# A change to a kernel

A Trainium2 kernel in raw Bass. Each change is traced through the code before it is run; then its result is given, and at the end why.

## The inputs

From the reference program:

~~~python
D_MODEL = 2048
BATCH = 1
SEQ = 512
DEPTH = 2
DEC_BATCH = 8
DEC_SEQ = 4
PAST_LEN = 512
PAGE_SIZE = 128
F32 = jnp.float32
GROUP_W = D_MODEL // 4
RET_HEADS = 4
RET_DV = GROUP_W // RET_HEADS
RET_DK = RET_DV // 2
RET_CHUNK = 128
SB_HEADS = 4
SB_HD = GROUP_W // SB_HEADS
SB_BLOCK = 128
DSA_HEADS = 4
DSA_HD = GROUP_W // DSA_HEADS
IDX_HEADS = 8
IDX_HD = 64
DSA_TOPK_MAX = 256
DSA_BLOCK = 128
DSA_CACHE_W = 2 * DSA_HD + IDX_HD
RW_HD = 64
RW_HEADS = GROUP_W // RW_HD
RW_DECAY_LORA = 96
RW_A_LORA = 96
SHIFT_W = 3 * GROUP_W + RW_DECAY_LORA + RW_A_LORA
RW_LN_EPS = 64e-5
NORM_EPS = 1e-6
ROPE_BASE = 10000.0
IN_COLS = sum(n for _, n in COL_SIZES)
kernel_name = 'hybrid_ret_sb_dsa_rwkv7_step'
_drawn_inputs = setup_inputs
def setup_inputs(seed: int = 0) -> dict:
    key = jax.random.key(seed)
    ks = jax.random.split(key, 24)
    n_pages = PAST_LEN // PAGE_SIZE
    n_used = DEC_BATCH * n_pages
    n_pool = n_used + max(1, n_used // 4)
    nrm = lambda k, s, sc: sc * jax.random.normal(k, s, F32)
    x_prompt = nrm(ks[0], (BATCH, SEQ, D_MODEL), 1.0)
    x_sample = nrm(ks[1], (DEC_BATCH, DEC_SEQ, D_MODEL), 1.0)
    cache_sb_kv = nrm(ks[2], (DEPTH, n_pool, PAGE_SIZE, 2, SB_HEADS, SB_HD), 1.0)
    cache_dsa = nrm(ks[3], (DEPTH, n_pool, PAGE_SIZE, DSA_CACHE_W), 1.0)
    state_ret = nrm(ks[4], (DEPTH, DEC_BATCH, RET_HEADS, RET_DK, RET_DV), 0.5)
    state_wkv = nrm(ks[5], (DEPTH, DEC_BATCH, RW_HEADS, RW_HD, RW_HD), 0.3)
    state_shift = nrm(ks[6], (DEPTH, DEC_BATCH, SHIFT_W), 1.0)
    page_table = jax.random.permutation(ks[7], n_pool)[:n_used].reshape(DEC_BATCH, n_pages).astype(jnp.int32)
    norm_g = 1.0 + nrm(ks[8], (DEPTH, D_MODEL), 0.02)
    w_in = nrm(ks[9], (DEPTH, D_MODEL, IN_COLS), D_MODEL ** -0.5)
    shift_mu = jax.random.uniform(ks[10], (DEPTH, SHIFT_W), F32)
    rw_w0 = jax.random.uniform(ks[11], (DEPTH, GROUP_W), F32, -3.0, 0.0)
    rw_w2 = nrm(ks[12], (DEPTH, RW_DECAY_LORA, GROUP_W), 0.5 * RW_DECAY_LORA ** -0.5)
    rw_a0 = nrm(ks[13], (DEPTH, GROUP_W), 0.1)
    rw_a2 = nrm(ks[14], (DEPTH, RW_A_LORA, GROUP_W), 0.5 * RW_A_LORA ** -0.5)
    rw_kk = 0.85 + nrm(ks[15], (DEPTH, GROUP_W), 0.05)
    rw_ka = 1.0 + nrm(ks[16], (DEPTH, GROUP_W), 0.05)
    rw_rk = nrm(ks[17], (DEPTH, RW_HEADS, RW_HD), 0.1)
    rw_lnx_w = 1.0 + nrm(ks[18], (DEPTH, GROUP_W), 0.02)
    rw_lnx_b = nrm(ks[19], (DEPTH, GROUP_W), 0.01)
    w_out = nrm(ks[20], (DEPTH, D_MODEL, D_MODEL), D_MODEL ** -0.5)
    final_g = 1.0 + nrm(ks[21], (D_MODEL,), 0.02)
    return {'x_prompt': x_prompt, 'x_sample': x_sample, 'cache_sb_kv': cache_sb_kv, 'cache_dsa': cache_dsa,
            'state_ret': state_ret, 'state_wkv': state_wkv, 'state_shift': state_shift, 'page_table': page_table,
            'norm_g': norm_g, 'w_in': w_in, 'shift_mu': shift_mu, 'rw_w0': rw_w0, 'rw_w2': rw_w2,
            'rw_a0': rw_a0, 'rw_a2': rw_a2, 'rw_kk': rw_kk, 'rw_ka': rw_ka, 'rw_rk': rw_rk,
            'rw_lnx_w': rw_lnx_w, 'rw_lnx_b': rw_lnx_b, 'w_out': w_out, 'final_g': final_g}
def setup_inputs(seed=0):
    import zlib
    import numpy as np
    out = dict(_drawn_inputs(seed))
    spreads = {}
    factors = {'rw_kk': 3.144, 'rw_lnx_w': 6.727, 'rw_lnx_b': 24.228, 'final_g': 7.618}
    for name, (base, spread) in spreads.items():
        noise = np.random.default_rng([zlib.crc32(name.encode()), seed]).standard_normal(out[name].shape)
        drawn = base * np.exp(spread * noise) if base else spread * noise
        out[name] = jnp.asarray(drawn.astype(out[name].dtype))
    for name, factor in factors.items():
        out[name] = (out[name] * factor).astype(out[name].dtype)
    return out
~~~

## The kernel

This version passes the check below. Parts that the changes do not touch are left out, as marked.

~~~python
from contextlib import ExitStack, contextmanager
from itertools import chain
import numpy as np
import concourse.bass as bass
from concourse import mybir
F32 = mybir.dt.float32
F32R = mybir.dt.float32r
I32 = mybir.dt.int32
ALU = mybir.AluOpType
ACT = mybir.ActivationFunctionType
AX = mybir.AxisListType
P = 128
D = 2048
KT = D // P
DEPTH = 2
NP = 512
NB = 8
DS = 4
NS = NB * DS
NT = NP + NS
QB = NP // P
TT = QB + 1
# ... lines 23 to 28 left out
LORA = 96
TOPK = 128
TOPK_S = (PAST + DS) // 4
C = 64
# ... lines 33 to 47 left out
ROW_G, ROW_W0, ROW_A0, ROW_KK, ROW_KA, ROW_RK, ROW_LNW, ROW_LNB, ROW_MU = 0, 16, 20, 24, 28, 32, 36, 40, 44
PRM_ROWS = ROW_MU + 14
def constants():
    f = np.float32
    at, parts = {}, []
    def add(name, a):
        a = np.asarray(a, f).reshape(len(a), -1)
        full = np.zeros((P, a.shape[1]), f)
        full[: len(a)] = a
        at[name] = (sum(x.shape[1] for x in parts), a.shape[1])
        parts.append(full)
# ... lines 59 to 92 left out
    row = np.arange(P) % NS
# ... lines 94 to 104 left out
AT, TABLE = constants()
KEPT = AT["chunk_in"][0]
SPREAD = AT["spread"][0]
@contextmanager
def stage(nc, signals):
    with nc.Block() as block:
        yield block
    nc.gpsimd.sem_clear(range(signals[0].num, signals[-1].num + 1))
    nc.all_engine_barrier()
class Steps:
    def __init__(self, engine, sem):
        self.engine, self.sem, self.n = engine, sem, 0
# ... lines 117 to 120 left out
    def wait(self):
        self.engine.wait_ge(self.sem, self.n)
# ... lines 123 to 125 left out
class Loads:
    def __init__(self, engine, sem):
        self.engine, self.sem, self.n = engine, sem, 0
    def __call__(self, out, in_):
        self.n += 16
        self.engine.dma_start(out, in_).then_inc(self.sem, 16)
    def wait(self):
        self.engine.wait_ge(self.sem, self.n)
def inverse_root(act, logged, x, scale=1.0, at=0):
    act.activation(x, x, ACT.Ln, scale=scale).then_inc(logged, 1)
    act.wait_ge(logged, at + 1)
    return act.activation(x, x, ACT.Exp, scale=-0.5)
def inverse_roots(act, scaled, logged, powered, x, scale=1.0):
    for i in range(4):
        act.wait_ge(scaled, 2 * i + 2)
        act.activation(x[:, i, :], x[:, i, :], ACT.Ln, scale=scale).then_inc(logged, 1)
    for i in range(4):
        act.wait_ge(logged, i + 1)
        act.activation(x[:, i, :], x[:, i, :], ACT.Exp, scale=-0.5).then_inc(powered, 1)
class Core:
    def __init__(self, tensors):
        self.consts = tensors["consts"]
        self.x_prompt = tensors["x_prompt"]
        self.x_sample = tensors["x_sample"]
# ... lines 150 to 154 left out
        self.page_table = tensors["page_table"]
        self.norm_g = tensors["norm_g"]
        self.w_in = tensors["w_in"]
        self.shift_mu = tensors["shift_mu"]
        self.rw_w0 = tensors["rw_w0"]
        self.rw_w2 = tensors["rw_w2"]
        self.rw_a0 = tensors["rw_a0"]
        self.rw_a2 = tensors["rw_a2"]
        self.rw_kk = tensors["rw_kk"]
        self.rw_ka = tensors["rw_ka"]
        self.rw_rk = tensors["rw_rk"]
        self.rw_lnx_w = tensors["rw_lnx_w"]
        self.rw_lnx_b = tensors["rw_lnx_b"]
        self.w_out = tensors["w_out"]
        self.final_g = tensors["final_g"]
        self.y_prompt = tensors["y_prompt"]
        self.y_sample = tensors["y_sample"]
# ... lines 172 to 181 left out
def scope(nc, ctx):
    def sb(name, shape, dt=F32):
        return ctx.enter_context(nc.sbuf_tensor(name, shape, dt))
# ... lines 185 to 223 stand in the diff
    return sb(f"{name}_hi", [P, KT, NT], F32R), sb(f"{name}_lo", [P, KT, NT], F32R)
def mix_rows(k):
    return k.mix_spill.rearrange("g p (i t) -> g p i t", t=NT)
RAW, RING, QUARTER = 3, 4, 4
UNITS = 16
class Stream:
    def __init__(self, k, take, w_l, tiles, source, place, due=()):
        self.k, self.w_l, self.tiles, self.place = k, w_l, tiles, place
        self.s_hi, self.s_lo = source
        self.loaded = [next(take) for _ in range(RAW)]
        self.rounded, self.parted, self.used, self.kept_a, self.kept_v = (next(take) for _ in range(5))
        self.shrunk, self.halved, self.opened, self.gated, self.spilled, self.ready = (next(take) for _ in range(6))
        self.x_arrived = [next(take) for _ in range(4)]
        self.pieces = 4 * len(tiles)
# ... lines 238 to 243 left out
        self.squares = None
        self.gate_of = {i: n for n, i in enumerate(i for i, t in enumerate(tiles) if t[2] in ("gate", "silu"))}
        self.spill_after = {i: g for g, i in enumerate(due)}
        count = [0] * RAW
        self.arrived = []
# ... lines 249 to 251 left out
    def tile_kept(self, engine, i):
        engine.wait_ge(self.kept_a, i + 1)
        engine.wait_ge(self.kept_v, i + 1)
    def product(self, i):
        return self.place(i)[:, :, 0:HALF_N]
    def pe(self, pe):
        k = self.k
        for u in range(self.pieces):
# ... lines 260 to 262 left out
            if q == 0 and i >= 2:
                if self.tiles[i - 2][2] != "add":
                    pe.wait_ge(self.kept_a, i - 1)
                pe.wait_ge(self.kept_v, i - 1)
            pe.wait_ge(self.parted, u + 1)
            for t in range(QUARTER):
                f = QUARTER * q + t
                first, last_k = f == 0, f == KT - 1
# ... lines 271 to 278 left out
    def load(self, sp, u):
        i, q = self.order[u]
        col, twice = self.tiles[i][:2]
        part = slice(QUARTER * q, QUARTER * q + QUARTER)
        dst = self.k.raw[:, u % RAW, :, :]
# ... lines 284 to 290 left out
    def load_x(self, sp, i):
        sp.dma_start(self.k.xT[:, i, :], x_rows(self.k)[:, i, :]).then_inc(self.x_arrived[i % 4], 16)
# ... lines 293 to 380 left out
            if i is not None and self.tiles[i][2] == "add":
# ... lines 382 to 393 left out
class Beside:
    def __init__(self, stream, starts):
        self.stream, self.starts = stream, starts
        self.marks = []
    def pe(self, pe, programs):
        units = self.stream.pe(pe)
        given = 0
        for start, program in zip(self.starts, programs):
            before, own = [], []
# ... lines 403 to 416 left out
        for _ in units:
            pass
    def follow(self, engine, programs, until):
        for (before, own), program in zip(self.marks, programs):
# ... lines 421 to 435 left out
def meet(engine, left, n):
    engine.drain().then_inc(left, 1)
    engine.wait_ge(left, 5 * n)
def front(nc, k, l):
    with ExitStack() as ctx:
        sb, ps = scope(nc, ctx)
        weight_buffers(k, "in", sb)
        acc = ps("acc", [P, 2, 2, 512])
        bank = ps("bank", [P, 4, 512])
        slots = lambda region, n: [region[:, NT * i:NT * i + NT] for i in range(n)]
        tiles = []
        for (col, _), out in zip(RET_TILES[0:8], slots(k.R0, 8)):
            tiles.append((col, False, "keep", out))
        for (col, _), out in zip(SB_TILES[0:12], slots(k.R1, 12)):
            tiles.append((col, False, "keep", out))
        for n, (col, _) in enumerate(RET_TILES[8:12]):
            tiles.append((col, False, "gate", k.mix[:, n, :]))
        for (col, width), out in zip(DSA_TILES[0:12], slots(k.R2, 12)):
            tiles.append((col, width == 64, "keep", out))
        for n, (col, _) in enumerate(SB_TILES[12:16]):
            tiles.append((col, False, "gate", k.mix[:, n, :]))
        for (col, _), out in zip(RW_TILES[0:14], slots(k.R0, 14)):
            tiles.append((col, False, "keep", out))
        for n, (col, _) in enumerate(DSA_TILES[12:16]):
            tiles.append((col, False, "gate", k.mix[:, n, :]))
        for (col, _), out in zip(RW_TILES[14:18], slots(k.R0, 18)[14:18]):
            tiles.append((col, False, "silu", out))
        w_l = k.w_in[bass.ds(l, 1)].rearrange("a (k p) c -> p (a k) c", p=P)
        take = iter(k.front)
        stream = Stream(k, take, w_l, tiles, [[h[:, t, :] for t in range(KT)] for h in k.h], lambda i: acc[:, i % 2], due=(23, 39, 57))
        left = next(take)
        first = k.front.index(left) + 1
        mixers = [Retention(k, l, take, stream, bank, left)]
        after = k.front.index(mixers[0].cleared) + 1
# ... lines 470 to 474 left out
        with stage(nc, k.front) as block:
            @block.tensor
            def _(pe):
                beside.pe(pe, [m.pe(pe) for m in mixers])
            @block.scalar
            def _(act):
                head.act(act)
                beside.follow(act, [m.act(act) for m in mixers], stream.act_until)
            @block.vector
            def _(dve):
                head.dve(dve)
                beside.follow(dve, [m.dve(dve) for m in mixers], stream.dve_until)
            @block.gpsimd
            def _(pool):
                beside.follow(pool, [m.pool(pool) for m in mixers], None)
            @block.sync
            def _(sp):
# ... lines 492 to 497 stand in the diff
    k.w_lo = sb(f"{name}_w_lo", [P, RING, QUARTER, P], F32R)
class Squares:
    def __init__(self, k, take, sums):
        self.k, self.sums, self.sq = k, sums, k.scratch
        self.total = k.R0[:, KT * NT:KT * NT + NT]
        self.squared, self.added, self.summed, self.logged = (next(take) for _ in range(4))
    def square(self, act, t):
        if t >= 3:
            act.wait_ge(self.added, t - 2)
        act.activation(self.sq[:, t % 2, :] if t else self.total, self.k.xT[:, t, :], ACT.Square).then_inc(self.squared, 1)
    def add(self, dve, t):
        dve.wait_ge(self.squared, t + 1)
        if t >= 2:
            dve.wait_ge(self.added, t - 1)
        dve.tensor_tensor(self.total, self.total, self.sq[:, t % 2, :], ALU.add).then_inc(self.added, 1)
    def sum(self, pe):
        k, sums = self.k, self.sums
        pe.wait_ge(self.added, KT - 1)
        pe.matmul(sums[:, 0, :], k.c("ones"), self.total[:, 0:NP], start=True, stop=True)
        pe.matmul(sums[:, 1, 0:NS], k.c("ones"), self.total[:, NP:NT], start=True, stop=True).then_inc(self.summed, 1)
    def root(self, act):
        k, sums = self.k, self.sums
        act.wait_ge(self.summed, 1)
        act.activation(k.rs[:, 0:NP], sums[:, 0, :], ACT.Ln, scale=1.0 / D, bias=k.c("eps")).then_inc(self.logged, 1)
        act.activation(k.rs[:, NP:NT], sums[:, 1, 0:NS], ACT.Ln, scale=1.0 / D, bias=k.c("eps")).then_inc(self.logged, 1)
        act.wait_ge(self.logged, 2)
        act.activation(k.rs, k.rs, ACT.Exp, scale=-0.5)
class Normalized:
    def __init__(self, k, l, take, stream, hT):
        self.k, self.l, self.stream, self.hT = k, l, stream, hT
        self.normed, self.rounded, self.prm_arrived = (next(take) for _ in range(3))
    def sp(self, sp):
        k = self.k
        sp.dma_start(k.prm[:, :], k.prm_spill[bass.ds(self.l, 1)].rearrange("a p n -> (a p) n")).then_inc(self.prm_arrived, 16)
        self.stream.sp_until(sp, 0)
    def act(self, act):
# ... lines 534 to 536 left out
        for q in range(4):
            for t in range(4 * q, 4 * q + 4):
                act.wait_ge(self.normed, t + 1)
                act.copy(k.h[0][:, t, :], self.hT[:, t, :]).then_inc(self.rounded, 1)
            if q == 0:
                stream.round_piece(act, 2)
                stream.round_piece(act, 3)
# ... lines 544 to 549 stand in the diff
        for q in range(4):
            for t in range(4 * q, 4 * q + 4):
                dve.scalar_tensor_tensor(self.hT[:, t, :], k.xT[:, t, :], k.prm[:, ROW_G + t:ROW_G + t + 1], k.rs, ALU.mult, ALU.mult).then_inc(self.normed, 1)
# ... lines 553 to 557 left out
                dve.tensor_tensor(k.h[1][:, t, :], self.hT[:, t, :], k.h[0][:, t, :], ALU.subtract).then_inc(stream.ready, 1)
            if q == 1:
# ... lines 560 to 565 stand in the diff
    k.w_lo = sb(f"{name}_w_lo", [P, RING, QUARTER, P], F32R)
class Output:
    def __init__(self, k, l, take, bank):
# ... lines 569 to 576 left out
        tiles = [(P * i, False, "add", k.xT[:, i, :]) for i in range(KT)]
        self.stream = Stream(k, take, w_l, tiles, (self.hi, self.lo), lambda i: bank[:, 2:8:5, :] if i % 2 else bank[:, 0:2, :])
        self.rounded = next(take)
        self.stream.squares = self.squares = Squares(k, take, bank[:, 3:5, :])
    def mixed(self, t):
        return self.k.mix[:, t - 12, :] if t >= 12 else self.k.mix_back[:, t, :]
    def round_mix(self, act, t):
        act.copy(self.hi[t], self.mixed(t)).then_inc(self.rounded, 1)
# ... lines 585 to 587 left out
    def pe(self, units, pe):
        for _ in units:
            pass
        self.squares.sum(pe)
    def act(self, act):
        self.stream.act_at = 3
        self.stream.act_until(act, 4 * self.stream.pieces + 16)
        self.squares.root(act)
    def dve(self, dve):
        self.stream.dve_at = 3
        self.stream.dve_until(dve, 4 * self.stream.pieces + 16)
    def sp(self, sp):
        k, stream = self.k, self.stream
        stream.sp_at = 1
        for i in range(4):
# ... lines 603 to 715 stand in the diff
    def __init__(self, k, l, take, stream, bank, left):
        self.k, self.l, self.stream, self.bank, self.left = k, l, stream, bank, left
        self.swapped, self.sined, self.cosined, self.rotated, self.decayed = (next(take) for _ in range(5))
        self.turned_v, self.turned_k, self.values, self.keys = (next(take) for _ in range(4))
        self.scored, self.masked, self.grown, self.made, self.kept, self.carried = (next(take) for _ in range(6))
        self.loaded, self.stored, self.spread, self.advanced = (next(take) for _ in range(4))
        self.squared, self.summed, self.logged, self.powered, self.cleared = (next(take) for _ in range(5))
        at = 8 * NT
# ... lines 724 to 728 left out
        self.sq = k.R0[:, at:at + 2176].rearrange("p (i t) -> p i t", t=NT)
# ... lines 730 to 735 left out
    def pe(self, pe):
        k, ft, bank = self.k, self.ft, self.bank
# ... lines 738 to 749 left out
        for a in range(TT):
            n, cols = tokens(a)
# ... lines 752 to 764 left out
        def scores(c):
# ... lines 766 to 768 left out
            for h in range(4):
                col = P * (h // 2)
# ... lines 771 to 804 left out
        for h in range(4):
            col = NS * (h // 2)
# ... lines 807 to 843 left out
        k, bank = self.k, self.bank
# ... lines 845 to 877 left out
        k, ft, bank = self.k, self.ft, self.bank
# ... lines 879 to 973 left out
    def sp(self, sp):
        k, l = self.k, self.l
        load, store = Loads(sp, self.loaded), Loads(sp, self.stored)
# ... lines 977 to 992 left out
        self.k, self.l, self.stream, self.bank, self.left = k, l, stream, bank, left
        self.turned_v, self.turned_s, self.rowed_v, self.rowed_s, self.stored = (next(take) for _ in range(5))
        self.scored, self.lowered, self.sized, self.shrunk, self.opened, self.stepped, self.logged = (next(take) for _ in range(7))
        self.weighted, self.summed_up, self.exped, self.own, self.applied, self.kept = (next(take) for _ in range(6))
        self.paged, self.turned, self.copied_v, self.copied_s, self.matched = (next(take) for _ in range(5))
        self.missed, self.summed, self.added, self.left_over, self.consumed = (next(take) for _ in range(5))
        self.loaded = [next(take) for _ in range(RING_P)]
# ... lines 1000 to 1003 left out
        self.pages = k.R0[:, 0:4096].rearrange("p (a x) -> p a x", x=512)
# ... lines 1005 to 1015 left out
        k, ft, bank, kv = self.k, self.ft, self.bank, self.kv
# ... lines 1017 to 1113 left out
        k, bank = self.k, self.bank
# ... lines 1115 to 1177 left out
        k, bank = self.k, self.bank
# ... lines 1179 to 1191 left out
            dve.tensor_tensor(g[:, 0:P], g[:, 0:P], k.c("before"), ALU.mult).then_inc(self.logged, 1)
        def add(h, b):
            u, n, x = QB * h + b, NP - P * b, self.blk(self.logs, h, b)
            dve.wait_ge(self.weighted, u + 1)
            dve.tensor_tensor(x, x, bank[:, 2, 0:n], ALU.add).then_inc(self.summed_up, 1)
# ... lines 1197 to 1251 left out
    def pool(self, pool):
        k = self.k
        pool.sem_clear(range(k.reused[0].num, k.reused[-1].num + 1))
        for h in range(4):
            pool.wait_ge(self.exped, QB * (h + 1))
            for b in range(QB):
                w = self.blk(self.logs, h, b, 0, P)
                last = pool.tensor_tensor(w, w, k.c("before"), ALU.mult)
            last.then_inc(self.own, 1)
        meet(pool, self.left, 2)
        yield
    def sp(self, sp):
        k, l = self.k, self.l
        store = Loads(sp, self.stored)
# ... lines 1266 to 1298 left out
def take_top(dve, step, rounds, top, score, work, first=0):
# ... lines 1300 to 1303 left out
RING_C = 6
class Sparse:
    def __init__(self, k, l, take, stream, bank, left):
        self.k, self.l, self.stream, self.bank, self.left = k, l, stream, bank, left
        self.turned_in, self.rowed_v, self.rowed_s, self.weighed, self.stored, self.wv_stored, self.wv_loaded = (next(take) for _ in range(7))
        self.multiplied, self.rectified, self.added, self.looked, self.biased, self.exped, self.normed = (next(take) for _ in range(7))
        self.turned, self.copied, self.applied, self.kept, self.own, self.arranged, self.wx_loaded = (next(take) for _ in range(7))
# ... lines 1311 to 1313 left out
        self.loaded = [next(take) for _ in range(RING_C)]
        self.cleared = next(take)
# ... lines 1316 to 1327 left out
        self.pages = k.R1[:, 3976:3976 + 384 * RING_C].rearrange("p (x c) -> p x c", c=384)
# ... lines 1329 to 1340 left out
        k, ft, bank, tm = self.k, self.ft, self.bank, self.tm
# ... lines 1342 to 1428 left out
        for _ in range(16):
# ... lines 1430 to 1449 left out
        k, ft, bank = self.k, self.ft, self.bank
# ... lines 1451 to 1507 left out
        act.activation(self.logit, self.logit, ACT.Exp, bias=self.small[:, 0, 0:1], accum_out=self.small[:, 0, 1:2]).then_inc(self.exped, 1)
# ... lines 1509 to 1513 left out
        k, ft, bank, tm, score, work = self.k, self.ft, self.bank, self.tm, self.score, self.work
# ... lines 1515 to 1526 left out
        def add(q, h):
            u, w = 8 * q + h, P * (q + 1)
            s, g = score[:, 0:w], tm[:, q, 320 + h:321 + h]
            dve.wait_ge(self.rectified, u + 1)
            if h == 0:
                last = dve.tensor_scalar(s, self.rel[:, u % 2, 0:w], g, None, ALU.mult)
            else:
                last = dve.scalar_tensor_tensor(s, self.rel[:, u % 2, 0:w], g, s, ALU.mult, ALU.add)
            last.then_inc(self.added, 1)
            dve.wait_ge(self.added, u + 1)
# ... lines 1537 to 1638 left out
        store, valued = Loads(sp, self.stored), Loads(sp, self.valued)
# ... lines 1640 to 1646 left out
        load = Loads(sp, self.wv_loaded)
# ... lines 1648 to 1693 left out
        self.k, self.l, self.stream, self.bank, self.left = k, l, stream, bank, left
        self.loaded, self.lora_loaded, self.stored, self.turned, self.rowed_a, self.rowed_v, self.headed = (next(take) for _ in range(7))
        self.differed, self.shifted, self.negated, self.doubled, self.opened, self.logged, self.halved = (next(take) for _ in range(7))
# ... lines 1697 to 1936 left out
    def pool(self, pool):
        meet(pool, self.left, 4)
        yield
# ... lines 1940 to 1961 left out
PAIRS = NC // 2
# ... lines 1963 to 1966 left out
class DeltaRule:
# ... lines 1968 to 2196 left out
    def act(self, act):
# ... lines 2198 to 2201 left out
        def copy(g, name, n, out=None):
            act.wait_ge(made[name], g + 1)
            act.copy(self.of(out or name, g), self.plane(n)).then_inc(kept[name], 1)
# ... lines 2205 to 2236 left out
        def square(o):
            y, sq, *_ = self.norm_parts(o)
            act.wait_ge(kept["centered"], o + 1)
            if o >= 1:
                act.wait_ge(kept["stepped_o"], o)
            act.activation(sq, y, ACT.Square).then_inc(kept["squared"], 1)
        def root(o):
            *_, sums = self.norm_parts(o)
            sq = self.norm_parts(o)[1]
            act.wait_ge(made["spread"], o + 1)
            act.activation(sq, sums, ACT.Ln, scale=1.0 / C, bias=k.c("ln_eps")).then_inc(kept["logged"], 1)
            act.wait_ge(kept["logged"], o + 1)
            act.activation(sq, sq, ACT.Exp, scale=-0.5).then_inc(kept["rooted"], 1)
# ... lines 2250 to 2292 left out
    def dve(self, dve):
# ... lines 2294 to 2298 left out
        def add(g, name, n, out, other):
            dve.wait_ge(made[name], g + 1)
            dve.tensor_tensor(self.of(out, g), self.plane(n), self.of(other, g), ALU.add).then_inc(kept[name], 1)
# ... lines 2302 to 2349 left out
        def finish(o):
            y, sq, gains, offsets, out, _ = self.norm_parts(o)
# ... lines 2352 to 2401 left out
    def pool(self, pool):
        kept = self.kept
        eye = self.mask("eye64")
        def unit(g):
            pool.wait_ge(kept["n"], g + 1)
            pool.tensor_tensor(self.of("d", g), self.of("n", g), eye, ALU.add).then_inc(kept["d1"], 1)
        unit(0)
        for g in range(1, PAIRS):
            unit(g)
        yield
    def sp(self, sp):
        k, l, samples = self.k, self.l, self.samples
        load, back, store = Loads(sp, self.loaded), Loads(sp, self.returned), Loads(sp, self.stored)
# ... lines 2415 to 2443 left out
class Samples:
    def __init__(self, k, l, sb, tmp):
        self.k, self.l, self.tmp = k, l, tmp
        self.vec = sb("rs_vec", [P, DS, 6, C])
        self.state = sb("rs_state", [P, HALF, C])
        self.mine = sb("rs_mine", [P, DS, HALF])
        self.other = sb("rs_other", [P, DS, HALF])
        self.sa = sb("rs_sa", [P, HALF])
        self.y = sb("rs_y", [P, DS, HALF])
    def load(self, load):
        for s in range(NB):
            for half in range(2):
                load(self.vec[16 * s + half:16 * s + 16:2], self.k.sample_rows.rearrange("(s t) (v h d) -> s h t v d", t=DS, v=6, h=H8)[s])
# ... lines 2457 to 2477 left out
def rwkv(nc, k, l):
    with ExitStack() as ctx:
        sb, ps = scope(nc, ctx)
# ... lines 2481 to 2483 left out
            def _(pe):
                for _ in rule.pe(pe):
                    pass
            @block.scalar
            def _(act):
                for _ in rule.act(act):
                    pass
            @block.vector
            def _(dve):
                for _ in rule.dve(dve):
                    pass
            @block.gpsimd
            def _(pool):
                for _ in rule.pool(pool):
                    pass
            @block.sync
            def _(sp):
                for _ in rule.sp(sp):
                    pass
# ... lines 2503 to 2505 left out
OUTPUTS = [("y_prompt", (1, NP, D)), ("y_sample", (NB, DS, D)),
           ("p_sb", (DEPTH, 1, NP, 2, 4, P)), ("p_dsa", (DEPTH, 1, NP, DSA_W)), ("p_ret", (DEPTH, 1, 4, 64, P)),
           ("p_wkv", (DEPTH, 1, H8, 64, 64)), ("p_shift", (DEPTH, 1, SHIFT_W)),
           ("s_sb", (DEPTH, NB, DS, 2, 4, P)), ("s_dsa", (DEPTH, NB, DS, DSA_W)), ("s_ret", (DEPTH, NB, 4, 64, P)),
           ("s_wkv", (DEPTH, NB, H8, 64, 64)), ("s_shift", (DEPTH, NB, SHIFT_W))]
FRONT_SIGNALS = 140
MIX_BACK = 203232
BOTH_AT = 84864
OUT_AT = BOTH_AT + 4 * 24 * NT
def build(nc, tensors):
# ... lines 2516 to 2522 stand in the diff
        k.prm = sb("prm", [P, PRM_ROWS])
        k.pages = sb("pages", [1, NB * PAGES], I32)
        k.scratch = sb("scratch", [P, 2, NT])
        k.mix = sb("mix", [P, 4, NT])
        k.R0 = sb("region_0", [P, R0_SIZE])
        k.xT = k.R0[:, 0:KT * NT].rearrange("p (i t) -> p i t", t=NT)
        k.rs = k.R0[:, R0_SIZE - NT:R0_SIZE]
        k.ft = k.R0[:, 0:SLOTS * NT].rearrange("p (s t) -> p s t", t=NT)
        k.prm_spill = nc.dram_tensor("prm_spill", (DEPTH, P, PRM_ROWS), F32, kind="Internal").ap()
# ... lines 2532 to 2534 left out
        k.out_tiles = nc.alloc_sbuf_tensor_at("out_tiles", [P, 12, NT], F32R, offset=OUT_AT + 8 * RING * QUARTER * P)
        k.mix_spill = nc.dram_tensor("mix_spill", (3, P, 4 * NT), F32, kind="Internal").ap()
        k.x_spill = nc.dram_tensor("x_spill", (P, KT * NT), F32, kind="Internal").ap()
# ... lines 2538 to 2564 stand in the diff
                k.both = scope(nc, layer)[0]("regions_1_2", [P, 2 * R1_SIZE])
                k.R1, k.R2 = k.both[:, 0:R1_SIZE], k.both[:, R1_SIZE:2 * R1_SIZE]
                place_d(k)
                with ExitStack() as most:
                    k.h = split_pair(scope(nc, most)[0], "h")
                    front(nc, k, l)
                rwkv(nc, k, l)
        store_y(nc, k)
def kernel(**inputs):
# ... lines 2574 to 2580 left out
    for name, a in arrays.items():
        tensors[name[3:]] = nc.dram_tensor(name, a.shape, mybir.dt.from_np(a.dtype), kind="ExternalInput").ap()
    for name, shape in OUTPUTS:
        tensors[name] = nc.dram_tensor("out_" + name, shape, F32, kind="ExternalOutput").ap()
# ... lines 2585 to 2587 left out
~~~

## The check

Each version is built for the chip and then run in the instruction-level simulator with its race detector on. The run must end, and the outputs must be finite and agree with the reference within bounds. A version can fail by a data race, a semaphore race, a deadlock, NaN or inf, wrong values, a read of memory that it has not written, or a refusal by the build. The simulator fills memory that was never written with NaN and refuses most reads of bytes that still belong to an earlier tile.

## Change 1, to the kernel above

~~~diff
--- before.py
+++ after.py
@@ -185,39 +185,6 @@
     def ps(name, shape):
         return ctx.enter_context(nc.psum_tensor(name, shape, F32))
     return sb, ps
-def turn(nc, k, name, jobs):
-    turned, kept_v, kept_s = k.signals[:3]
-    R = 4
-    with ExitStack() as ctx:
-        _, ps = scope(nc, ctx)
-        banks = ps(f"{name}_banks", [P, R, 512])
-        with stage(nc, k.signals) as block:
-            @block.tensor
-            def _(pe):
-                for n, (pieces, _) in enumerate(jobs):
-                    if n >= R:
-                        before = n - R
-                        pe.wait_ge(kept_v if before % 2 == 0 else kept_s, before // 2 + 1)
-                    at = 0
-                    for piece in pieces:
-                        rows, cols = piece.shape
-                        last = pe.transpose(banks[0:cols, n % R, at:at + rows], piece, k.c("ident")[0:rows, 0:rows])
-                        at += rows
-                    last.then_inc(turned, 1)
-            def copies(engine, copy, kept, odd):
-                for n, (_, outs) in enumerate(jobs):
-                    if n % 2 != odd:
-                        continue
-                    engine.wait_ge(turned, n + 1)
-                    for m, (view, dst) in enumerate(outs):
-                        last = copy(dst, view(banks[:, n % R, :]))
-                    last.then_inc(kept, 1)
-            @block.vector
-            def _(dve):
-                copies(dve, dve.tensor_copy, kept_v, 0)
-            @block.scalar
-            def _(act):
-                copies(act, act.copy, kept_s, 1)
 HALF_N = NT // 2
 R0_SIZE, R1_SIZE = 10368, 12 * NT
 def split_pair(sb, name):
@@ -492,6 +459,7 @@
                 head.sp(sp)
                 beside.follow(sp, [m.sp(sp) for m in mixers], stream.sp_until)
                 sp.wait_ge(stream.spilled, 16 * 3)
+                sp.wait_ge(k.x_spilled, 16)
 def weight_buffers(k, name, sb):
     k.raw = sb(f"{name}_w_raw", [P, RAW, QUARTER, P])
     k.w_hi = sb(f"{name}_w_hi", [P, RING, QUARTER, P], F32R)
@@ -544,6 +512,7 @@
                 stream.act_at = 1
             elif q < 3:
                 stream.act_until(act, 8 * q)
+        act.wait_ge(k.x_spilled, 16)
     def dve(self, dve):
         k, stream = self.k, self.stream
         dve.wait_ge(self.prm_arrived, 16)
@@ -560,6 +529,7 @@
                 stream.dve_at = 1
             if 1 <= q < 3:
                 stream.dve_until(dve, 8 * q)
+        dve.wait_ge(k.x_spilled, 16)
 def weight_buffers(k, name, sb):
     k.raw = sb(f"{name}_w_raw", [P, RAW, QUARTER, P])
     k.w_hi = sb(f"{name}_w_hi", [P, RING, QUARTER, P], F32R)
@@ -603,113 +573,259 @@
             stream.load_x(sp, i)
         stream.sp_until(sp, 4 * stream.pieces + 16)
         sp.wait_ge(stream.spilled, 16 * KT)
-def turn_x(nc, k, rows):
-    jobs = []
-    for a in range(TT):
-        n = P if a < QB else NS
-        for q in range(4):
-            jobs.append(([rows[0:n, a, P * (4 * q + i):P * (4 * q + i + 1)] for i in range(4)],
-                         [(lambda b, n=n: b[:, 0:4 * n].rearrange("p (i t) -> p i t", t=n), k.xT[:, 4 * q:4 * q + 4, a * P:a * P + n])]))
-    turn(nc, k, "xin", jobs)
-def norm(nc, k, name, gains, out):
-    with stage(nc, k.signals) as block:
-        @block.vector
-        def _(dve):
-            for t in range(KT):
-                dve.scalar_tensor_tensor(out[:, t, :], k.xT[:, t, :], gains[:, t:t + 1], k.rs, ALU.mult, ALU.mult)
-def load_parameters(nc, k):
-    with ExitStack() as ctx:
-        sb, _ = scope(nc, ctx)
-        rows = sb("prm_rows", [DEPTH * PRM_ROWS, P])
-        columns = sb("prm_columns", [P, DEPTH * PRM_ROWS])
-        loaded, cleared, stored = k.signals[:3]
-        with stage(nc, k.signals) as block:
+def x_rows(k):
+    return k.x_spill.rearrange("p (k t) -> p k t", t=NT)
+def tokens(a):
+    return (P, slice(a * P, a * P + P)) if a < QB else (NS, slice(NP, NT))
+class Parameters:
+    def __init__(self, k, take, sb, bank):
+        self.k, self.bank = k, bank
+        self.rows = sb("prm_rows", [DEPTH * PRM_ROWS, P])
+        self.columns = sb("prm_columns", [P, DEPTH * PRM_ROWS])
+        self.cleared, self.loaded, self.turned, self.kept, self.stored = (next(take) for _ in range(5))
+        self.loads = DEPTH * 12
+    def sp(self, sp):
+        k, rows = self.k, self.rows
+        sp.wait_ge(self.cleared, 1)
+        load = Loads(sp, self.loaded)
+        for l in range(DEPTH):
+            def full(row, ap, n):
+                row += PRM_ROWS * l
+                load(rows[row:row + n, :], ap[l:l + 1].rearrange("a (n p) -> (a n) p", p=P))
+            full(ROW_G, k.norm_g, KT)
+            for row, ap in ((ROW_W0, k.rw_w0), (ROW_A0, k.rw_a0), (ROW_KK, k.rw_kk), (ROW_KA, k.rw_ka),
+                            (ROW_LNW, k.rw_lnx_w), (ROW_LNB, k.rw_lnx_b)):
+                full(row, ap, 4)
+            rk = PRM_ROWS * l + ROW_RK
+            load(rows[rk:rk + 4, :], k.rw_rk[l:l + 1].rearrange("a (j h) d -> (a j) (h d)", h=2))
+            mu, at = k.shift_mu[l:l + 1], PRM_ROWS * l + ROW_MU
+            for first, col, n in ((0, 0, 4), (5, 608, 8)):
+                load(rows[at + first:at + first + n, :], mu[:, col:col + P * n].rearrange("a (n p) -> (a n) p", p=P))
+            for slot, col in ((4, 512), (13, 1632)):
+                load(rows[at + slot:at + slot + 1, 0:LORA], mu[:, col:col + LORA])
+        sp.wait_ge(self.kept, 1)
+        store = Loads(sp, self.stored)
+        for l in range(DEPTH):
+            store(k.prm_spill[l], self.columns[:, PRM_ROWS * l:PRM_ROWS * l + PRM_ROWS])
+        store.wait()
+    def pe(self, pe):
+        n = DEPTH * PRM_ROWS
+        pe.wait_ge(self.loaded, 16 * self.loads)
+        pe.transpose(self.bank[:, 0:n], self.rows[:, :], self.k.c("ident")[0:n, 0:n]).then_inc(self.turned, 1)
+    def dve(self, dve):
+        dve.wait_ge(self.turned, 1)
+        dve.tensor_copy(self.columns[:, :], self.bank[:, 0:DEPTH * PRM_ROWS]).then_inc(self.kept, 1)
+TURNS = 4 * TT
+BANKS = 4
+def job(n):
+    a, q = divmod(n, 4)
+    rows, cols = tokens(a)
+    return a, q, rows, cols
+class Beginning:
+    PARAMETERS_AT = 12
+    def __init__(self, k, take, sb, ps):
+        self.k = k
+        self.rows = sb("x_in_rows", [P, TT, D])
+        self.total = sb("x_total", [P, 2, 512])
+        self.sq = sb("x_squares", [P, 2, 512])
+        self.banks = ps("xin_banks", [P, BANKS, 512])
+        self.sums = ps("first_sums", [P, 2, 512])
+        self.eyes, self.table, self.turned, self.kept, self.squared, self.added, self.summed, self.logged = (next(take) for _ in range(8))
+        self.x_came = [next(take) for _ in range(TT)]
+    def load_x(self, act):
+        k = self.k
+        for a in range(TT):
+            n, _ = tokens(a)
+            rows = k.x_prompt[0, P * a:P * a + P, :] if a < QB else k.x_sample.rearrange("b t d -> (b t) d")
+            act.dma_start(self.rows[0:n, a, :], rows).then_inc(self.x_came[a], 16)
+        act.dma_start(k.table[:, 2 * P:KEPT], k.consts[:, 2 * P:KEPT]).then_inc(self.table, 16)
+    def place(self, a, q):
+        return self.total[:, a % 2, :] if q == 0 else self.sq[:, q % 2, :]
+    def pe(self, pe, parameters):
+        k = self.k
+        pe.wait_ge(self.eyes, 16)
+        for n in range(TURNS):
+            a, q, rows, cols = job(n)
+            if q == 0:
+                pe.wait_ge(self.x_came[a], 16)
+            if n >= BANKS:
+                pe.wait_ge(self.kept, n - BANKS + 1)
+            for i in range(4):
+                t = 4 * q + i
+                last = pe.transpose(self.banks[:, n % BANKS, rows * i:rows * i + rows], self.rows[0:rows, a, P * t:P * t + P], k.c("ident")[0:rows, 0:rows])
+            last.then_inc(self.turned, 1)
+            if n == self.PARAMETERS_AT:
+                parameters.pe(pe)
+            if q == 1 and a >= 1:
+                self.sum(pe, a - 1)
+        self.sum(pe, TT - 1)
+    def sum(self, pe, a):
+        n, _ = tokens(a)
+        out = self.sums[:, 0, P * a:P * a + P] if a < QB else self.sums[:, 1, 0:NS]
+        pe.wait_ge(self.added, 3 * a + 3)
+        for i in range(4):
+            last = pe.matmul(out, self.k.c("ones"), self.total[:, a % 2, n * i:n * i + n], start=(i == 0), stop=(i == 3))
+        last.then_inc(self.summed, 1)
+    def dve(self, dve, parameters):
+        for n in range(TURNS):
+            a, q, rows, cols = job(n)
+            dve.wait_ge(self.turned, n + 1)
+            dve.tensor_copy(self.k.xT[:, 4 * q:4 * q + 4, cols], self.banks[:, n % BANKS, 0:4 * rows].rearrange("p (i t) -> p i t", t=rows)).then_inc(self.kept, 1)
+            if n == self.PARAMETERS_AT + 1:
+                parameters.dve(dve)
+    def act(self, act):
+        k, sums = self.k, self.sums
+        for n in range(TURNS):
+            a, q, rows, cols = job(n)
+            act.wait_ge(self.kept, n + 1)
+            if q == 0 and a >= 2:
+                act.wait_ge(self.summed, a - 1)
+            if q == 3:
+                act.wait_ge(self.added, 3 * a + 1)
+            elif q >= 1 and a >= 1:
+                act.wait_ge(self.added, 3 * a)
+            act.activation(self.place(a, q)[:, 0:4 * rows].rearrange("p (i t) -> p i t", t=rows), k.xT[:, 4 * q:4 * q + 4, cols], ACT.Square).then_inc(self.squared, 1)
+        act.dma_start(x_rows(k), k.xT[:, :, :]).then_inc(k.x_spilled, 16)
+        act.wait_ge(self.table, 16)
+        act.wait_ge(self.summed, TT)
+        act.activation(k.rs[:, 0:NP], sums[:, 0, :], ACT.Ln, scale=1.0 / D, bias=k.c("eps")).then_inc(self.logged, 1)
+        act.activation(k.rs[:, NP:NT], sums[:, 1, 0:NS], ACT.Ln, scale=1.0 / D, bias=k.c("eps")).then_inc(self.logged, 1)
+        act.wait_ge(self.logged, 2)
+        act.activation(k.rs, k.rs, ACT.Exp, scale=-0.5)
+    def pool(self, pool):
+        added = 0
+        for n in range(TURNS):
+            a, q, rows, cols = job(n)
+            if q == 0:
+                continue
+            total = self.total[:, a % 2, 0:4 * rows]
+            pool.wait_ge(self.squared, n + 1)
+            if q >= 2:
+                pool.wait_ge(self.added, added)
+            pool.tensor_tensor(total, total, self.place(a, q)[:, 0:4 * rows], ALU.add).then_inc(self.added, 1)
+            added += 1
+def begin(nc, k):
+    with ExitStack() as own:
+        sb, ps = scope(nc, own)
+        take = iter(k.front)
+        x = Beginning(k, take, sb, ps)
+        parameters = Parameters(k, take, sb, ps("prm_bank", [P, 512]))
+        pages = next(take)
+        with stage(nc, k.front) as block:
+            @block.sync
+            def _(sp):
+                sp.dma_start(k.table[:, 0:2 * P], k.consts[:, 0:2 * P]).then_inc(x.eyes, 16)
+                sp.dma_start(k.pages[:, :], k.page_table.rearrange("a b -> (a b)").unsqueeze(0)).then_inc(pages, 16)
+                parameters.sp(sp)
+                sp.wait_ge(pages, 16)
+            @block.scalar
+            def _(act):
+                x.load_x(act)
+                x.act(act)
+            @block.tensor
+            def _(pe):
+                x.pe(pe, parameters)
             @block.vector
             def _(dve):
-                dve.memset(rows[:, :], 0.0).then_inc(cleared, 1)
+                dve.memset(parameters.rows[:, :], 0.0).then_inc(parameters.cleared, 1)
+                x.dve(dve, parameters)
+            @block.gpsimd
+            def _(pool):
+                x.pool(pool)
+class Ending:
+    def __init__(self, k, take, sb, ps):
+        self.k = k
+        self.gains = sb("gain_rows", [P, D])
+        self.y = sb("y", [P, TT, D])
+        self.rs = sb("token_roots", [P, TT])
+        self.banks = ps("yout_banks", [P, BANKS, 512])
+        self.root_bank = ps("root_bank", [P, 512])
+        self.gains_came, self.roots_turned, self.roots_kept, self.turned, self.kept_v, self.scaled, self.gained, self.stored = (next(take) for _ in range(8))
+        self.by_v = [n % 5 in (0, 2, 4) for n in range(TURNS)]
+    def count(self, by_v, n):
+        return sum(v == by_v for v in self.by_v[0:n])
+    def out(self, n):
+        a, q, rows, _ = job(n)
+        return self.y[0:rows, a, 512 * q:512 * q + 512]
+    def gain(self, n):
+        _, q, rows, _ = job(n)
+        return self.gains[0:rows, 512 * q:512 * q + 512]
+    def sp(self, sp):
+        k = self.k
+        sp.dma_start(self.gains[:, :], k.final_g.unsqueeze(0).to_broadcast([P, D])).then_inc(self.gains_came, 16)
+        store = Loads(sp, self.stored)
+        for a in range(TT):
+            n, _ = tokens(a)
+            sp.wait_ge(self.kept_v, self.count(True, 4 * a + 4))
+            sp.wait_ge(self.gained, self.count(False, 4 * a + 4))
+            rows = k.y_prompt[0, P * a:P * a + P, :] if a < QB else k.y_sample.rearrange("b t d -> (b t) d")
+            store(rows, self.y[0:n, a, :])
+        store.wait()
+        sp.wait_ge(self.gains_came, 16)
+    def pe(self, pe):
+        k = self.k
+        for a in range(TT):
+            rows, cols = tokens(a)
+            last = pe.transpose(self.root_bank[0:rows, 16 * a:16 * a + 16], k.rs[0:16, cols], k.c("ident")[0:16, 0:16])
+        last.then_inc(self.roots_turned, 1)
+        for n in range(TURNS):
+            a, q, rows, cols = job(n)
+            if n >= BANKS:
+                before = n - BANKS
+                if self.by_v[before]:
+                    pe.wait_ge(self.kept_v, self.count(True, before + 1))
+                else:
+                    pe.wait_ge(self.scaled, self.count(False, before + 1))
+            for i in range(4):
+                last = pe.transpose(self.banks[0:rows, n % BANKS, P * i:P * i + P], k.xT[:, 4 * q + i, cols], k.c("ident"))
+            last.then_inc(self.turned, 1)
+    def dve(self, dve):
+        roots = self.root_bank[:, 0:16 * TT].rearrange("p (a r) -> p a r", r=16)
+        dve.wait_ge(self.roots_turned, 1)
+        dve.tensor_copy(self.rs[:, 0:QB], roots[:, 0:QB, 0]).then_inc(self.roots_kept, 1)
+        dve.tensor_copy(self.rs[0:NS, QB:TT], roots[0:NS, QB:TT, 0]).then_inc(self.roots_kept, 1)
+        dve.wait_ge(self.roots_kept, 2)
+        dve.wait_ge(self.gains_came, 16)
+        for n in range(TURNS):
+            if self.by_v[n]:
+                a, _, rows, _ = job(n)
+                dve.wait_ge(self.turned, n + 1)
+                dve.scalar_tensor_tensor(self.out(n), self.banks[0:rows, n % BANKS, :], self.rs[0:rows, a:a + 1], self.gain(n), ALU.mult, ALU.mult).then_inc(self.kept_v, 1)
+    def act(self, act):
+        act.wait_ge(self.roots_kept, 2)
+        for n in range(TURNS):
+            if not self.by_v[n]:
+                a, _, rows, _ = job(n)
+                act.wait_ge(self.turned, n + 1)
+                act.activation(self.out(n), self.banks[0:rows, n % BANKS, :], ACT.Copy, scale=self.rs[0:rows, a:a + 1]).then_inc(self.scaled, 1)
+    def pool(self, pool):
+        pool.wait_ge(self.gains_came, 16)
+        done = 0
+        for n in range(TURNS):
+            if not self.by_v[n]:
+                done += 1
+                pool.wait_ge(self.scaled, done)
+                pool.tensor_tensor(self.out(n), self.out(n), self.gain(n), ALU.mult).then_inc(self.gained, 1)
+def store_y(nc, k):
+    with ExitStack() as ctx:
+        sb, ps = scope(nc, ctx)
+        end = Ending(k, iter(k.front), sb, ps)
+        with stage(nc, [k.x_spilled] + k.front) as block:
             @block.sync
             def _(sp):
-                sp.wait_ge(cleared, 1)
-                load = Loads(sp, loaded)
-                for l in range(DEPTH):
-                    def full(row, ap, n):
-                        row += PRM_ROWS * l
-                        load(rows[row:row + n, :], ap[l:l + 1].rearrange("a (n p) -> (a n) p", p=P))
-                    full(ROW_G, k.norm_g, KT)
-                    for row, ap in ((ROW_W0, k.rw_w0), (ROW_A0, k.rw_a0), (ROW_KK, k.rw_kk), (ROW_KA, k.rw_ka),
-                                    (ROW_LNW, k.rw_lnx_w), (ROW_LNB, k.rw_lnx_b)):
-                        full(row, ap, 4)
-                    rk = PRM_ROWS * l + ROW_RK
-                    load(rows[rk:rk + 4, :], k.rw_rk[l:l + 1].rearrange("a (j h) d -> (a j) (h d)", h=2))
-                    mu, at = k.shift_mu[l:l + 1], PRM_ROWS * l + ROW_MU
-                    for first, col, n in ((0, 0, 4), (5, 608, 8)):
-                        load(rows[at + first:at + first + n, :], mu[:, col:col + P * n].rearrange("a (n p) -> (a n) p", p=P))
-                    for slot, col in ((4, 512), (13, 1632)):
-                        load(rows[at + slot:at + slot + 1, 0:LORA], mu[:, col:col + LORA])
-                load.wait()
-        turn(nc, k, "prm", [([rows[:, :]], [(lambda b: b[:, 0:DEPTH * PRM_ROWS], columns[:, :])])])
-        with stage(nc, k.signals) as block:
-            @block.sync
-            def _(sp):
-                store = Loads(sp, stored)
-                for l in range(DEPTH):
-                    store(k.prm_spill[l], columns[:, PRM_ROWS * l:PRM_ROWS * l + PRM_ROWS])
-                store.wait()
-def x_rows(k):
-    return k.x_spill.rearrange("p (k t) -> p k t", t=NT)
-def store_x(nc, k):
-    stored, *rest = k.signals
-    with ExitStack() as ctx:
-        _, ps = scope(nc, ctx)
-        squares = Squares(k, iter(rest), ps("first_sums", [P, 2, 512]))
-        with stage(nc, k.signals) as block:
-            @block.sync
-            def _(sp):
-                store = Loads(sp, stored)
-                store(x_rows(k), k.xT[:, :, :])
-                store.wait()
+                end.sp(sp)
             @block.scalar
             def _(act):
-                for t in range(KT):
-                    squares.square(act, t)
-                squares.root(act)
+                end.act(act)
             @block.tensor
             def _(pe):
-                squares.sum(pe)
+                end.pe(pe)
             @block.vector
             def _(dve):
-                for t in range(1, KT):
-                    squares.add(dve, t)
-def store_y(nc, k):
-    with ExitStack() as ctx:
-        sb, _ = scope(nc, ctx)
-        rows = sb("fg_rows", [KT, P])
-        fg = sb("fg", [P, KT])
-        yT = sb("yT", [P, KT, NT])
-        y = sb("y", [P, TT, D])
-        moved, = k.signals[:1]
-        with stage(nc, k.signals) as block:
-            @block.sync
-            def _(sp):
-                sp.dma_start(rows[:, :], k.final_g.rearrange("(n p) -> n p", p=P)).then_inc(moved, 16)
-                sp.wait_ge(moved, 16)
-        turn(nc, k, "fgt", [([rows[:, :]], [(lambda b: b[:, 0:KT], fg[:, :])])])
-        norm(nc, k, "final", fg, yT)
-        jobs = []
-        for a in range(TT):
-            n = P if a < QB else NS
-            for q in range(4):
-                jobs.append(([yT[:, 4 * q + i, a * P:a * P + n] for i in range(4)], [(lambda b, n=n: b[0:n, :], y[0:n, a, 512 * q:512 * q + 512])]))
-        turn(nc, k, "yout", jobs)
-        with stage(nc, k.signals) as block:
-            @block.sync
-            def _(sp):
-                store = Loads(sp, moved)
-                store(k.y_prompt.rearrange("b (a p) d -> p (b a) d", p=P), y[:, 0:QB, :])
-                store(k.y_sample.rearrange("b t d -> (b t) d"), y[0:NS, QB, :])
-                store.wait()
-def tokens(a):
-    return (P, slice(a * P, a * P + P)) if a < QB else (NS, slice(NP, NT))
+                end.dve(dve)
+            @block.gpsimd
+            def _(pool):
+                end.pool(pool)
 def side_by_side(n, width):
     return lambda b: b[:, 0:width * n].rearrange("p (i t) -> p i t", t=n)
 class Retention:
@@ -2516,7 +2632,7 @@
     k = Core(tensors)
     with ExitStack() as ctx, nc.allow_non_contiguous_dma(reason="rows of a few values"):
         sb, _ = scope(nc, ctx)
-        k.signals = [ctx.enter_context(nc.semaphore(f"signal_{i}")) for i in range(16)]
+        k.x_spilled = ctx.enter_context(nc.semaphore("x_spilled"))
         k.front = [ctx.enter_context(nc.semaphore(f"front_{i}")) for i in range(FRONT_SIGNALS)]
         k.table = sb("table", [P, KEPT])
         k.c = lambda name: k.table[:, AT[name][0]:AT[name][0] + AT[name][1]]
@@ -2538,27 +2654,8 @@
         k.sample_rows = nc.dram_tensor("sample_rows", (NS, 6 * GW), F32, kind="Internal").ap()
         k.sample_y = nc.dram_tensor("sample_y", (NS, GW), F32, kind="Internal").ap()
         k.sample_w = nc.dram_tensor("sample_w", (NS, 8), F32, kind="Internal").ap()
-        arrived, arrived_x = k.signals[:2]
-        with ExitStack() as own:
-            sb2, _ = scope(nc, own)
-            rows = sb2("x_in_rows", [P, TT, D])
-            with stage(nc, k.signals) as block:
-                @block.sync
-                def _(sp):
-                    load = Loads(sp, arrived)
-                    load(k.table[:, :], k.consts[:, 0:KEPT])
-                    load(k.pages[:, :], k.page_table.rearrange("a b -> (a b)").unsqueeze(0))
-                    load.wait()
-                @block.scalar
-                def _(act):
-                    load = Loads(act, arrived_x)
-                    load(rows[:, 0:QB, :], k.x_prompt.rearrange("b (a p) d -> p (b a) d", p=P))
-                    load(rows[0:NS, QB, :], k.x_sample.rearrange("b t d -> (b t) d"))
-                    load.wait()
-            turn_x(nc, k, rows)
-            store_x(nc, k)
-        load_parameters(nc, k)
         nc.scalar.preload_act_table_set("natural_log_exp_and_others")
+        begin(nc, k)
         with nc.Fori(0, DEPTH) as l:
             nc.scalar.preload_act_table_set("natural_log_exp_and_others")
             with ExitStack() as layer:
~~~

### Trace

1. Hunks in order.
 - `turn` removed, with its PSUM ring and `k.signals[:3]`.
 - `front`: sp gains `sp.wait_ge(k.x_spilled, 16)`.
 - `Normalized.act` and `Normalized.dve`: the same wait at their ends.
 - `turn_x`, `norm`, `load_parameters`, `store_x` and old `store_y` removed. `Parameters`, `Beginning`, `begin`, `Ending` and new `store_y` added: buffers `x_in_rows`, `x_total`, `x_squares`, `prm_rows`, `prm_columns`, `gain_rows`, `y`, `token_roots`; PSUM `xin_banks` (4), `first_sums` (2), `prm_bank`, `yout_banks` (4), `root_bank`. `tokens` moves up.
 - `build`: `k.signals` replaced by one semaphore `x_spilled`; the load stages become `begin(nc, k)`, after the activation table preload.

2. Space. `begin` uses 7 of 8 PSUM banks, `store_y` 5. In SBUF, 40960 + 4096 + 4096 + 512 + 464 bytes from about `BOTH_AT` = 84864 ends near 134992, far below the limit. Semaphores: `begin` takes 8 + 5 + 5 + 1 = 19 of 140; `Ending` takes 8.

3. Table loading. sp writes `k.table[:, 0:2 * P]` on `eyes`; ACT's DMA writes `2 * P:KEPT` on `table`. The halves are disjoint and cover 0:KEPT. PE waits for `eyes` only, yet reads `ident` and `ones`. Are those the first 256 columns? The order in `constants` is left out, so this stays open. `eps` is read after both PE's eventual `summed` and `act.wait_ge(self.table, 16)`, so it is covered in either half.

4. x transposes. PE at n=0 waits `x_came[0]`, and each a has its own semaphore. n=4 waits `kept` 1, n=16 waits 13, n=19 waits 16; DVE's copy of job n gives `kept` n+1. So bank n%4 is rewritten only after its reader finished, and PE and DVE never meet in one bank. For a=4, rows=32: the inputs are [32,128], the identity is 32×32, and the outputs are [128,32] at 32*i. `xT[:, 4q:4q+4, 512:544]` matches 4×32.

5. Squares ring. q=0 goes to `total[a%2]`, q=1 to sq[1], q=2 to sq[0], q=3 to sq[1]. Could sq[1] be overwritten early? q=3 waits `added` 3a+1, the add of q=1. For a≥1, q=1 and q=2 wait `added` 3a, all adds of the previous a. For q=0, a≥2, `summed` a-1 means sum(a-2) has read that half. Pool waits `squared` n+1, and for q≥2 its own `added`, so the read after write across Pool instructions has its semaphore. These are ordered.

6. Could this cycle deadlock? PE at n=5 runs sum(0), which waits `added` 3. That needs squares 0 to 3, then `kept` 4, from transposes already issued. At n=13 sum(2) waits 9, needing squares through n=11; square 8 needs `summed` 1, from sum(0) at n=5. Square 16 needs `summed` 3, from sum(2) at n=13. The last sum(4) waits 15, after n=19. No cycle.

7. Sum accumulation. Four matmuls per a, `start=(i == 0)`, into columns P*a of one bank. The Trainium skill (PSUM) says the first matmul clears bits over the whole bank, not data. Does that harm an earlier group? Each group finishes before the next starts, and none reopens, so earlier columns keep their sums. ACT reads `sums` only after `summed` 5, when PE has finished with those banks. Ln to Exp on `k.rs` has `logged` 2.

8. Parameters. DMAs per layer: 1 + 6 + 1 + 2 + 2 = 12; for two layers 24, and `loads` = 24, so PE waits 384, the full total. The chain is memset, `cleared`, loads, `loaded`, transpose [116,128], `turned`, copy, `kept`, stores. PE enters at n=12, between jobs; DVE enters at n=13 after waiting `turned` 14. PE needs only `kept` 9 or 10 for n=12 and 13 and sum(2), while DVE reaches those without the parameters, so neither blocks the other. sp waits both stores. Short LORA rows are zeroed by the memset.

9. The spill outliving its stage. ACT issues `act.dma_start(x_rows(k), k.xT[:, :, :])` after `kept` 20, so every xT byte is written. Nothing in `begin` waits for it. `k.front` is cleared at stage end; is `x_spilled` cleared too? It is created outside `k.front`, so no. Its value reaches 16 once and satisfies both trips of the loop. `store_y` clears it last with `[k.x_spilled] + k.front`; the two are allocated consecutively, and every wait lies before a barrier.

10. Who overwrites xT (R0 columns 0:8704) while the spill still reads? In `front`, kept tiles go to R0 slots. ACT and DVE wait at the end of the head. Can a keep occur earlier, in `act_until(act, 8 * q)`? Product 0 needs f=15, hence the `ready` of t=15, which DVE gives only in q=3 after ACT rounded it; the partial calls stop at q<3. A keep needing product 0 there would block the head itself, so keeps come after. `k.rs` at 9824:10368 lies outside the spill.

11. Mixer sp and Pool programs also touch R0 (Retention's `at = 8 * NT`), and they do not wait on `x_spilled` first; sp waits at the very end. xT is also being read by DVE's normalization then, so writes there must already follow DVE or ACT work. But "follows normalization" is weaker than "follows the spill"; only steps from kept tiles or mixer work after the head inherit the new wait. The starts and marks lines are left out. On the printed lines `tile_kept` counts and Retention's products come after the head, carrying the order.

12. DRAM side. Output's `load_x` reads `x_spill` on sp in a later stage; sp waited 16 in `front`, so the write has landed. Output's own spill writes are later too.

13. `Ending` roots. `k.rs[0:16, cols]` transposes to [rows,16]. Every partition of `k.rs` holds the same sum, since it came from the ones matmul, so column 0 is the token's root. DVE copies 128×4 and 32×1, and DVE and ACT wait `roots_kept` 2. PSUM partitions 32:128 for a=4 are never read.

14. `Ending` ring. n%5 in (0,2,4) is DVE's; n=1 and 3 are ACT's. PE at n=4 waits for job 0: `kept_v` 1. At n=5, job 1: `scaled` 1. At n=19, job 15 is DVE's: count(True,16) = 10 (0,2,4,5,7,9,10,12,14,15). Each bank has one reader between PE writes. The DVE op has one PSUM tensor and one SBUF tensor, both starting at partition 0; Pool touches only `y` and `gains`, in SBUF, after `scaled` and `gains_came`.

15. ACT's `ACT.Copy` with a [P,1] scale: the Trainium skill (ScalarE) lists scale as an immediate or per-partition pointer, and copy is in every table set. For a=0, sp waits `kept_v` 2 (jobs 0, 2) and `gained` 2 (jobs 1, 3); the last is 12 and 8, total 20. All stores are waited. Arithmetic is x·root·gain, as before.

16. Removed names. `turn`, `norm` and `k.signals` have no printed user left; the omitted lines cannot be checked. `tokens` is still at module level before use.

17. Weighing. No fault follows from the printed lines. The riskiest new access is the spill's read of xT across the stage boundary, closed by `act.wait_ge(k.x_spilled, 16)` and its DVE twin before any R0 tile is kept. Residual doubt lies in the constants' order and mixer loads in omitted lines. The forecast is a pass.

Verdict before the run: it passes the check (chance of passing: 80 in 100).

### Result

The version passed the check. It also gave the right result on a Trainium2 chip.

## Why change 1 passed

A near version failed with a data race:

~~~text
PsumBankConflict: PSUM bank conflict (core 0): Activation READ(xin_banks) and the earlier DVE READ(xin_banks) both use PSUM bank 0, partitions 0-31, and nothing orders them: the earlier instruction is DVE instruction #2 and engine Activation is only synchronized with DVE instructions through #0.
Prior Instruction I-312 : DVE TensorCopy wait:S[front_2]>=1 out=[dt.float32@region_0_set:[[10368, 128], [544, 4], [1, 128]]] in=[dt.float32@xin_banks_set:[[2048, 128], [1, 512]]]  update:S[front_3]++1
[cut]
~~~

From that version to this one:

~~~diff
--- before.py
+++ after.py
@@ -651,5 +651,4 @@
             if n >= BANKS:
                 pe.wait_ge(self.kept, n - BANKS + 1)
-                pe.wait_ge(self.squared, n - BANKS + 1)
             for i in range(4):
                 t = 4 * q + i
@@ -679,5 +678,5 @@
         for n in range(TURNS):
             a, q, rows, cols = job(n)
-            act.wait_ge(self.turned, n + 1)
+            act.wait_ge(self.kept, n + 1)
             if q == 0 and a >= 2:
                 act.wait_ge(self.summed, a - 1)
@@ -686,6 +685,5 @@
             elif q >= 1 and a >= 1:
                 act.wait_ge(self.added, 3 * a)
-            act.activation(self.place(a, q)[:, 0:4 * rows], self.banks[:, n % BANKS, 0:4 * rows], ACT.Square).then_inc(self.squared, 1)
-        act.wait_ge(self.kept, TURNS)
+            act.activation(self.place(a, q)[:, 0:4 * rows].rearrange("p (i t) -> p i t", t=rows), k.xT[:, 4 * q:4 * q + 4, cols], ACT.Square).then_inc(self.squared, 1)
         act.dma_start(x_rows(k), k.xT[:, :, :]).then_inc(k.x_spilled, 16)
         act.wait_ge(self.table, 16)
~~~

The tightest place is the `xin_banks` ring, four PSUM banks shared by PE and a reader. In this version one engine alone reads them: DVE copies job n out after `dve.wait_ge(self.turned, n + 1)`, and PE rewrites bank n%4 only after `pe.wait_ge(self.kept, n - BANKS + 1)`. ACT takes its squares from SBUF, `k.xT[:, 4 * q:4 * q + 4, cols]`, behind `act.wait_ge(self.kept, n + 1)`, so it never touches those banks.

The near version had ACT square straight from `self.banks[:, n % BANKS, 0:4 * rows]` after `turned`, the same signal that releases DVE's copy. Nothing ordered the two reads. The message names them: an Activation READ and a DVE READ of `xin_banks`, bank 0, the DVE side being I-312, a TensorCopy into `region_0` that waits front_2 (`turned`) and increments front_3 (`kept`). Its PE wait on `squared` protected only the rewrite, not reader against reader.

The deciding rule is in the message and in the PSUM skill page: two engines may not use one bank and quadrant at once, reads against reads included; the page measured ScalarE-read with VectorE-read raising the error on trn2. The near version on the chip: not run.

The trace in hindsight. The forecast was right. Step 4 came nearest to what decides it: `kept` guards bank reuse. Step 6 has the squares wait for `kept`, but no step says that they read `xT` and not the banks. No step asked whether two engines read one `xin_banks` bank, the near version's fault, though step 4 has DVE as the bank's reader.

Step 8 is false in "PE needs only `kept` 9 or 10 for n=12 and 13 and sum(2)": n=13 waits `kept` 10, but sum(2) waits `added` 9, which needs the square of job 11 and so `kept` 12. DVE reaches that before the parameters, so the conclusion stands. Step 7 puts all the sums in one bank at columns P*a; sum(4) goes to `self.sums[:, 1, 0:NS]`, the other bank, which does not change its conclusion.

Step 3 left the constants' order open, and steps 10 and 11 rested on left-out lines of the head and mixers; the pass settles these for the checker, and the chip gave the right result.

To carry over. When a change lets a second engine read a PSUM bank, check that a wait orders the two readers themselves; a shared producer signal plus a wait before the rewrite does not, since reads against reads collide too.
